# Reordering of the output projection and of the layer-norm transposes across the tensor, scalar and vector engines, with the matching weight rounding and residual schedule

A Trainium2 kernel in raw Bass, reviewed for correctness before it was run.

## The reference

~~~python
import jax
import jax.numpy as jnp
from jax import lax
import numpy as np
D_MODEL = 1024
BATCH = 1
SEQ = 256
DEPTH = 2
N_HEADS = 16
HEAD_DIM = D_MODEL // N_HEADS
ROPE_DIM = HEAD_DIM // 4
ROPE_THETA = 500000.0
NSA_KV_HEADS = 4
NSA_GROUP = N_HEADS // NSA_KV_HEADS
CMP_BLOCK = 32
CMP_STRIDE = 16
CMP_HIDDEN = 256
SEL_BLOCK = 64
SEL_TOPK = 16
WINDOW = 512
NSA_Q_CHUNK = 128
NSA_Q_DIM = N_HEADS * HEAD_DIM
NSA_KV_DIM = NSA_KV_HEADS * HEAD_DIM
NSA_IN = NSA_Q_DIM + 6 * NSA_KV_DIM + 3 * N_HEADS
MOBA_BLOCK = 256
MOBA_TOPK = 3
MOBA_Q_CHUNK = 64
D_FF = -(-8 * D_MODEL // (3 * 256)) * 256
ALPHA = (2 * DEPTH) ** 0.25
BETA = (8 * DEPTH) ** -0.25
N_NSA = (DEPTH + 1) // 2
N_MOBA = DEPTH // 2
LN_EPS = 1e-5
LARGE = 1e30
kernel_name = 'hybrid_nsa_moba_deepnorm'
def rope_partial(x, pos):
    inv = ROPE_THETA ** (-jnp.arange(0, ROPE_DIM, 2, dtype=jnp.float32) / ROPE_DIM)
    ang = pos.astype(jnp.float32)[..., None] * inv
    cos = jnp.cos(ang)[:, :, None, :]
    sin = jnp.sin(ang)[:, :, None, :]
    xr = x[..., :ROPE_DIM].astype(jnp.float32)
    x1, x2 = xr[..., :ROPE_DIM // 2], xr[..., ROPE_DIM // 2:]
    rot = jnp.concatenate([x1 * cos - x2 * sin, x2 * cos + x1 * sin], axis=-1).astype(x.dtype)
    return jnp.concatenate([rot, x[..., ROPE_DIM:]], axis=-1)
def masked_softmax(s, mask):
    return jax.nn.softmax(jnp.where(mask, s, -LARGE), axis=-1)
def layer_norm(x, g, b):
    xf = x.astype(jnp.float32)
    mu = jnp.mean(xf, axis=-1, keepdims=True)
    var = jnp.mean(jnp.square(xf - mu), axis=-1, keepdims=True)
    y = (xf - mu) * lax.rsqrt(var + LN_EPS)
    return (y * g + b).astype(x.dtype)
def compress(k, pos_emb, w1, w2):
    B, S, G, hd = k.shape
    n_cmp = (S - CMP_BLOCK) // CMP_STRIDE + 1
    idx = jnp.arange(n_cmp)[:, None] * CMP_STRIDE + jnp.arange(CMP_BLOCK)[None, :]
    blocks = k[:, idx] + pos_emb[None, None, :, None, :]
    blocks = blocks.transpose(0, 3, 1, 2, 4).reshape(B, G, n_cmp, CMP_BLOCK * hd)
    return jax.nn.gelu(blocks @ w1) @ w2
def nsa_mixer(h, pos, w_in, w_o, ck_pos, ck_w1, ck_w2, cv_pos, cv_w1, cv_w2):
    B, S, _ = h.shape
    G, R, hd, CH = NSA_KV_HEADS, NSA_GROUP, HEAD_DIM, NSA_Q_CHUNK
    proj = h @ w_in
    q = rope_partial(proj[..., :NSA_Q_DIM].reshape(B, S, N_HEADS, hd), pos).reshape(B, S, G, R, hd)
    kv = proj[..., NSA_Q_DIM:NSA_Q_DIM + 6 * NSA_KV_DIM].reshape(B, S, 6, G, hd)
    gates = jax.nn.sigmoid(proj[..., NSA_Q_DIM + 6 * NSA_KV_DIM:].astype(jnp.float32)).reshape(B, S, G, R, 3)
    k_cmp = rope_partial(kv[:, :, 0], pos)
    v_cmp = kv[:, :, 1]
    k_sel = rope_partial(kv[:, :, 2], pos)
    v_sel = kv[:, :, 3]
    k_win = rope_partial(kv[:, :, 4], pos)
    v_win = kv[:, :, 5]
    kc = compress(k_cmp, ck_pos, ck_w1, ck_w2)
    vc = compress(v_cmp, cv_pos, cv_w1, cv_w2)
    n_cmp = kc.shape[2]
    cmp_start = jnp.arange(n_cmp) * CMP_STRIDE
    cmp_end = cmp_start + CMP_BLOCK - 1
    n_sel = S // SEL_BLOCK
    n_top = min(SEL_TOPK, n_sel)
    sel_ids = jnp.arange(n_sel)
    sel_start = sel_ids * SEL_BLOCK
    lo = jnp.maximum(cmp_start[:, None], sel_start[None, :])
    hi = jnp.minimum(cmp_end[:, None], sel_start[None, :] + SEL_BLOCK - 1)
    overlap = jnp.clip(hi - lo + 1, 0, None).astype(jnp.float32) / CMP_STRIDE
    ks_blk = k_sel.reshape(B, n_sel, SEL_BLOCK, G, hd).transpose(0, 3, 1, 2, 4)
    vs_blk = v_sel.reshape(B, n_sel, SEL_BLOCK, G, hd).transpose(0, 3, 1, 2, 4)
    kw_pad = jnp.pad(k_win, ((0, 0), (WINDOW, 0), (0, 0), (0, 0)))
    vw_pad = jnp.pad(v_win, ((0, 0), (WINDOW, 0), (0, 0), (0, 0)))
    scale = HEAD_DIM ** -0.5
    b_ix = jnp.arange(B)[:, None, None, None]
    g_ix = jnp.arange(G)[None, :, None, None]
    def step(c):
        qs = c * CH
        tq = qs + jnp.arange(CH)
        qc = lax.dynamic_slice_in_dim(q, qs, CH, axis=1)
        gc = lax.dynamic_slice_in_dim(gates, qs, CH, axis=1)
        s = jnp.einsum('bqgrd,bgnd->bgrqn', qc, kc).astype(jnp.float32) * scale
        m = cmp_end[None, :] <= tq[:, None]
        p_cmp = masked_softmax(s, m) * jnp.any(m, axis=-1)[:, None]
        o_cmp = jnp.einsum('bgrqn,bgnd->bqgrd', p_cmp.astype(vc.dtype), vc)
        imp = jnp.einsum('bgrqn,nj->bgqj', p_cmp, overlap)
        blk = tq // SEL_BLOCK
        causal = sel_start[None, :] <= tq[:, None]
        forced = (sel_ids[None, :] == 0) | (sel_ids[None, :] == blk[:, None]) | (sel_ids[None, :] == blk[:, None] - 1)
        score = jnp.where(forced, LARGE, jnp.where(causal, imp, -LARGE))
        _, sel = lax.top_k(score, n_top)
        kg = ks_blk[b_ix, g_ix, sel].reshape(B, G, CH, n_top * SEL_BLOCK, hd)
        vg = vs_blk[b_ix, g_ix, sel].reshape(B, G, CH, n_top * SEL_BLOCK, hd)
        kpos = sel[..., None] * SEL_BLOCK + jnp.arange(SEL_BLOCK)
        msel = (kpos <= tq[:, None, None]).reshape(B, G, 1, CH, n_top * SEL_BLOCK)
        s = jnp.einsum('bqgrd,bgqkd->bgrqk', qc, kg).astype(jnp.float32) * scale
        p = masked_softmax(s, msel)
        o_sel = jnp.einsum('bgrqk,bgqkd->bqgrd', p.astype(vg.dtype), vg)
        kwc = lax.dynamic_slice_in_dim(kw_pad, qs, CH + WINDOW, axis=1)
        vwc = lax.dynamic_slice_in_dim(vw_pad, qs, CH + WINDOW, axis=1)
        kpos_w = qs - WINDOW + jnp.arange(CH + WINDOW)
        dist = tq[:, None] - kpos_w[None, :]
        mw = (kpos_w[None, :] >= 0) & (dist >= 0) & (dist < WINDOW)
        s = jnp.einsum('bqgrd,bkgd->bgrqk', qc, kwc).astype(jnp.float32) * scale
        p = masked_softmax(s, mw)
        o_win = jnp.einsum('bgrqk,bkgd->bqgrd', p.astype(vwc.dtype), vwc)
        o = gc[..., 0:1] * o_cmp + gc[..., 1:2] * o_sel + gc[..., 2:3] * o_win
        return o.reshape(B, CH, NSA_Q_DIM).astype(h.dtype)
    out = lax.map(step, jnp.arange(S // CH))
    out = out.transpose(1, 0, 2, 3).reshape(B, S, NSA_Q_DIM)
    return out @ w_o
def moba_mixer(h, pos, w_in, w_o):
    B, S, _ = h.shape
    H, hd, CH, BLK = N_HEADS, HEAD_DIM, MOBA_Q_CHUNK, MOBA_BLOCK
    proj = h @ w_in
    q = rope_partial(proj[..., :D_MODEL].reshape(B, S, H, hd), pos)
    k = rope_partial(proj[..., D_MODEL:2 * D_MODEL].reshape(B, S, H, hd), pos)
    v = proj[..., 2 * D_MODEL:].reshape(B, S, H, hd)
    n_blk = -(-S // BLK)
    pad = n_blk * BLK - S
    kb = jnp.pad(k, ((0, 0), (0, pad), (0, 0), (0, 0))).reshape(B, n_blk, BLK, H, hd).transpose(0, 3, 1, 2, 4)
    vb = jnp.pad(v, ((0, 0), (0, pad), (0, 0), (0, 0))).reshape(B, n_blk, BLK, H, hd).transpose(0, 3, 1, 2, 4)
    kmean = jnp.mean(kb.astype(jnp.float32), axis=3)
    k_eff = min(MOBA_TOPK, max(n_blk - 1, 1))
    scale = HEAD_DIM ** -0.5
    b_ix = jnp.arange(B)[:, None, None, None]
    h_ix = jnp.arange(H)[None, :, None, None]
    blk_ids = jnp.arange(n_blk)
    def step(c):
        qs = c * CH
        tq = qs + jnp.arange(CH)
        cur = qs // BLK
        qc = lax.dynamic_slice_in_dim(q, qs, CH, axis=1)
        gate = jnp.einsum('bqhd,bhnd->bhqn', qc.astype(jnp.float32), kmean)
        gate = jnp.where(blk_ids < cur, gate, -LARGE)
        _, sel = lax.top_k(gate, k_eff)
        valid = sel < cur
        kg = kb[b_ix, h_ix, sel].reshape(B, H, CH, k_eff * BLK, hd)
        vg = vb[b_ix, h_ix, sel].reshape(B, H, CH, k_eff * BLK, hd)
        msel = jnp.broadcast_to(valid[..., None], valid.shape + (BLK,)).reshape(B, H, CH, k_eff * BLK)
        k_own = lax.dynamic_index_in_dim(kb, cur, axis=2, keepdims=False)
        v_own = lax.dynamic_index_in_dim(vb, cur, axis=2, keepdims=False)
        own_pos = cur * BLK + jnp.arange(BLK)
        mown = jnp.broadcast_to(own_pos[None, :] <= tq[:, None], (B, H, CH, BLK))
        s_sel = jnp.einsum('bqhd,bhqkd->bhqk', qc, kg).astype(jnp.float32) * scale
        s_own = jnp.einsum('bqhd,bhkd->bhqk', qc, k_own).astype(jnp.float32) * scale
        p = masked_softmax(jnp.concatenate([s_sel, s_own], axis=-1), jnp.concatenate([msel, mown], axis=-1))
        p = p.astype(vg.dtype)
        o = (jnp.einsum('bhqk,bhqkd->bqhd', p[..., :k_eff * BLK], vg)
             + jnp.einsum('bhqk,bhkd->bqhd', p[..., k_eff * BLK:], v_own))
        return o.reshape(B, CH, D_MODEL).astype(h.dtype)
    out = lax.map(step, jnp.arange(S // CH))
    out = out.transpose(1, 0, 2, 3).reshape(B, S, D_MODEL)
    return out @ w_o
def swiglu(h, wg, wu, wd):
    return (jax.nn.silu(h @ wg) * (h @ wu)) @ wd
def setup_inputs(seed: int = 0) -> dict:
    key = jax.random.key(seed)
    ks = jax.random.split(key, 20)
    def nrm(k, shape, s):
        return jax.random.normal(k, shape, jnp.float32) * s
    x = nrm(ks[0], (BATCH, SEQ, D_MODEL), 1.0)
    positions = jnp.broadcast_to(jnp.arange(SEQ, dtype=jnp.int32)[None, :], (BATCH, SEQ))
    nsa_col = np.ones((NSA_IN,), np.float32)
    for m in (1, 3, 5):
        s0 = NSA_Q_DIM + m * NSA_KV_DIM
        nsa_col[s0:s0 + NSA_KV_DIM] = BETA
    nsa_w_in = nrm(ks[1], (N_NSA, D_MODEL, NSA_IN), D_MODEL ** -0.5) * jnp.asarray(nsa_col)
    nsa_w_o = nrm(ks[2], (N_NSA, NSA_Q_DIM, D_MODEL), BETA * NSA_Q_DIM ** -0.5)
    nsa_ck_pos = nrm(ks[3], (N_NSA, CMP_BLOCK, HEAD_DIM), 0.02)
    nsa_ck_w1 = nrm(ks[4], (N_NSA, CMP_BLOCK * HEAD_DIM, CMP_HIDDEN), (CMP_BLOCK * HEAD_DIM) ** -0.5)
    nsa_ck_w2 = nrm(ks[5], (N_NSA, CMP_HIDDEN, HEAD_DIM), CMP_HIDDEN ** -0.5)
    nsa_cv_pos = nrm(ks[6], (N_NSA, CMP_BLOCK, HEAD_DIM), 0.02)
    nsa_cv_w1 = nrm(ks[7], (N_NSA, CMP_BLOCK * HEAD_DIM, CMP_HIDDEN), (CMP_BLOCK * HEAD_DIM) ** -0.5)
    nsa_cv_w2 = nrm(ks[8], (N_NSA, CMP_HIDDEN, HEAD_DIM), CMP_HIDDEN ** -0.5)
    moba_col = np.ones((3 * D_MODEL,), np.float32)
    moba_col[2 * D_MODEL:] = BETA
    moba_w_in = nrm(ks[9], (N_MOBA, D_MODEL, 3 * D_MODEL), D_MODEL ** -0.5) * jnp.asarray(moba_col)
    moba_w_o = nrm(ks[10], (N_MOBA, D_MODEL, D_MODEL), BETA * D_MODEL ** -0.5)
    ffn_wg = nrm(ks[11], (DEPTH, D_MODEL, D_FF), D_MODEL ** -0.5)
    ffn_wu = nrm(ks[12], (DEPTH, D_MODEL, D_FF), D_MODEL ** -0.5)
    ffn_wd = nrm(ks[13], (DEPTH, D_FF, D_MODEL), BETA * D_FF ** -0.5)
    ln1_g = 1.0 + nrm(ks[14], (DEPTH, D_MODEL), 0.02)
    ln1_b = nrm(ks[15], (DEPTH, D_MODEL), 0.02)
    ln2_g = 1.0 + nrm(ks[16], (DEPTH, D_MODEL), 0.02)
    ln2_b = nrm(ks[17], (DEPTH, D_MODEL), 0.02)
    return {'x': x, 'positions': positions,
            'nsa_w_in': nsa_w_in, 'nsa_w_o': nsa_w_o,
            'nsa_ck_pos': nsa_ck_pos, 'nsa_ck_w1': nsa_ck_w1, 'nsa_ck_w2': nsa_ck_w2,
            'nsa_cv_pos': nsa_cv_pos, 'nsa_cv_w1': nsa_cv_w1, 'nsa_cv_w2': nsa_cv_w2,
            'moba_w_in': moba_w_in, 'moba_w_o': moba_w_o,
            'ffn_wg': ffn_wg, 'ffn_wu': ffn_wu, 'ffn_wd': ffn_wd,
            'ln1_g': ln1_g, 'ln1_b': ln1_b, 'ln2_g': ln2_g, 'ln2_b': ln2_b}
def reference(x, positions, nsa_w_in, nsa_w_o, nsa_ck_pos, nsa_ck_w1, nsa_ck_w2,
              nsa_cv_pos, nsa_cv_w1, nsa_cv_w2, moba_w_in, moba_w_o,
              ffn_wg, ffn_wu, ffn_wd, ln1_g, ln1_b, ln2_g, ln2_b):
    for i in range(DEPTH):
        j = i // 2
        if i % 2 == 0:
            a = nsa_mixer(x, positions, nsa_w_in[j], nsa_w_o[j], nsa_ck_pos[j], nsa_ck_w1[j],
                          nsa_ck_w2[j], nsa_cv_pos[j], nsa_cv_w1[j], nsa_cv_w2[j])
        else:
            a = moba_mixer(x, positions, moba_w_in[j], moba_w_o[j])
        x = layer_norm(ALPHA * x + a, ln1_g[i], ln1_b[i])
        f = swiglu(x, ffn_wg[i], ffn_wu[i], ffn_wd[i])
        x = layer_norm(ALPHA * x + f, ln2_g[i], ln2_b[i])
    return x
_drawn_inputs = setup_inputs
def setup_inputs(seed=0):
    import zlib
    import numpy as np
    out = dict(_drawn_inputs(seed))
    spreads = {}
    factors = {'nsa_ck_pos': 32.116, 'nsa_ck_w1': 5.706, 'nsa_ck_w2': 5.522, 'nsa_cv_pos': 28.62}
    for name, (base, spread) in spreads.items():
        noise = np.random.default_rng([zlib.crc32(name.encode()), seed]).standard_normal(out[name].shape)
        drawn = base * np.exp(spread * noise) if base else spread * noise
        out[name] = jnp.asarray(drawn.astype(out[name].dtype))
    for name, factor in factors.items():
        out[name] = (out[name] * factor).astype(out[name].dtype)
    return out
~~~

## The kernel before

This version passed the check below.

Parts that the change does not touch are left out, as marked.

~~~python
import math
from contextlib import ExitStack
import numpy as np
import concourse.bass as bass
from concourse import mybir
S = 256
D = 1024
HD = 64
NH = 16
KV = 4
HALF = 2
P = 128
KT = D // P
FF = 2816
FC = 256
NFC = FF // FC
CB = 32
CS = 16
NCMP = (S - CB) // CS + 1
HID = 256
ROPE = HD // 4
THETA = 500000.0
ALPHA = (2 * 2) ** 0.25
EPS = 1e-5
SCALE = HD ** -0.5
NEG = -1e30
UNIT = 2048
SLOTS = 3
NSA_CHUNKS = 5
MOBA_CHUNKS = 6
U_NSA = 0
U_WO0 = U_NSA + 2 * NSA_CHUNKS
U_FF0 = U_WO0 + 4
U_MOBA = U_FF0 + 3 * NFC
U_WO1 = U_MOBA + 2 * MOBA_CHUNKS
U_FF1 = U_WO1 + 4
UNITS = U_FF1 + 3 * NFC
NSA_JOBS = 16
MOBA_JOBS = 8
JOBS = NSA_JOBS + MOBA_JOBS
def build(nc, x_rows, x_cols, stream, w_gates, w1, w2, cpos, positions, norms, out):
# ... lines 42 to 45 left out
    ALU = mybir.AluOpType
    ACT = mybir.ActivationFunctionType
    AX = mybir.AxisListType
    with ExitStack() as ctx:
        def sb(name, shape, dt=f32):
            return ctx.enter_context(nc.sbuf_tensor(name, shape, dt))
        def sem(name):
            return ctx.enter_context(nc.semaphore(name))
# ... lines 54 to 113 left out
        ps = ctx.enter_context(nc.psum_tensor("ps", [P, 8, 512], f32))
# ... lines 115 to 172 left out
        SMALL = 6
# ... lines 174 to 181 left out
        NSA = dict(jobs=NSA_JOBS, job=nsa_job, j0=0, a0=A_X)
        MOBA = dict(jobs=MOBA_JOBS, job=moba_job, j0=NSA_JOBS, a0=A_N1)
        MOBA_BANKS = [0, 2, 0, 2, 6, 6]
        SUM_BANK = [0, 4, 0, 4]
# ... lines 186 to 199 left out
        def _(sp):
# ... lines 201 to 205 left out
            with sp.Fori(1, UNITS // SLOTS) as t:
                for s in range(SLOTS):
                    sp.wait_ge(lo_ready, (t - 1) * SLOTS + s + 1)
                    unit = stream[bass.ds(t * SLOTS + s, 1), :, :].rearrange("a p n -> (a p) n")
                    sp.dma_start(raw[:, s, :], unit).then_inc(raw_in[s], 16)
            for part in range(4):
                sp.wait_ge(x_ready, 12 + part + 1)
                half, at = part // 2, slice(512 * (part % 2), 512 * (part % 2 + 1))
                sp.dma_start(out[half, :, at], x[:, half, at]).then_inc(stored, 16)
            sp.wait_ge(stored, 16 * 4)
        @block.gpsimd
        def _(gp):
# ... lines 218 to 255 left out
            def roots(l):
# ... lines 257 to 262 left out
                if l < 3:
                    gp.wait_ge(x_ready, 4 * (l + 1))
                    load_gain(l + 1)
            load_gain(0)
# ... lines 267 to 275 left out
        def _(act):
# ... lines 277 to 285 left out
            def round_unit(s, arrived, used):
                act.wait_ge(raw_in[s], arrived)
                if used is not None:
                    act.wait_ge(w_used, used)
                copy(w_hi[:, s, :], raw[:, s, :]).then_inc(hi_ready, 1)
            def round_to(end):
                for u in range(units[0], end):
                    round_unit(u % SLOTS, 16 * (u // SLOTS + 1), u - SLOTS + 1 if u >= SLOTS else None)
# ... lines 294 to 299 left out
            def copy_set(k):
                act.wait_ge(turned, k + 1)
                if k == Q0:
                    act.wait_ge(consts, 2)
                copy(set_target(k, 0, HD), (win_ps if k == KW else set_ps)[0:HD]).then_inc(set_a, 1)
            def x_hi(half):
                act.wait_ge(xT_in[half], 16)
# ... lines 307 to 317 left out
            round_to(4)
            act.wait_ge(w_used, 2)
            copy(rows[:, 0, :, :], ps[:, 0:2, :]).then_inc(evac, 1)
            round_to(5)
            act.wait_ge(evac, 1)
            act.wait_ge(a_lo_ready, A_X)
            write_twice(0, 4, 8)
            act.wait_ge(roped, 1)
            write_twice(0, 0, 4).then_inc(twice_ready, 1)
            round_to(6)
            act.wait_ge(w_used, 4)
            copy(rows[:, 1, :, :], ps[:, 2:4, :], SCALE).then_inc(evac, 1)
            round_to(8)
            act.wait_ge(w_used, 6)
            copy(rows[:, 0, :, :], ps[:, 0:2, :], SCALE).then_inc(evac, 1)
            copy_set(Q0)
            round_to(9)
            act.wait_ge(hid_done, 1)
            for kv in range(2):
# ... lines 337 to 341 left out
            last.then_inc(hid_ready, 1)
            round_to(10)
            act.wait_ge(w_used, 8)
            copy(rows[:, 1, :, :], ps[:, 2:4, :]).then_inc(evac, 1)
            copy_set(Q1)
# ... lines 347 to 349 left out
            nc.scalar.activation(gates[:, :, :, :].rearrange("p h n c -> p h (n c)"),
                                 ps[:, 0, 0:96].rearrange("p (h n) -> p h n", h=HALF),
                                 ACT.Sigmoid).then_inc(gates_ready, 1)
            round_to(11)
            act.wait_ge(s_cmp_ready, 1)
            nc.scalar.activation(e_cmp[:, :, :, :], e_cmp[:, :, :, :], ACT.Exp).then_inc(e_cmp_ready, 1)
            round_to(12)
            act.wait_ge(e_cmpT_done, 1)
            copy(e_cmpT, ps[:, 0, :].rearrange("p (b h r) -> p b h r", b=2, h=HALF)).then_inc(e_cmpT_ready, 1)
            copy_set(KS)
            copy_set(KW)
            act.dma_start(x[:, :, :], x_rows).then_inc(x_in, 16)
            round_to(U_WO0 + 2)
            def attend(jobs, job, j0, a0, evacuate_values):
                def exp(i):
                    b = i % 2
# ... lines 366 to 381 left out
                exp(0)
                exp(1)
                evacuate_values()
                for i in range(jobs):
                    act.wait_ge(pT_done, j0 + i + 1)
                    if i >= 2:
                        act.wait_ge(pv_done, j0 + i - 1)
                    copy(probsT[:, i % 2, 0:512], ps[:, 4, :]).then_inc(pT_ready_a, 1)
                    if i >= 2 and job(i - 2)[4]:
                        outputs_hi(i - 2)
                    if i + 2 < jobs:
                        exp(i + 2)
                for i in range(jobs - 2, jobs):
                    if job(i)[4]:
                        outputs_hi(i)
            def norm_hi(l):
                for half in range(HALF):
                    for part in range(2):
                        act.wait_ge(xT_done, 4 * l + 2 * half + part + 1)
                        copy(a_hi[:, half, 4 * part:4 * part + 4, :],
                             ps[:, 4 - SUM_BANK[l] + 2 * half + part, :].rearrange("p (k r) -> p k r", k=4)
                             ).then_inc(a_hi_ready, 1)
            def ffn(u0, c0):
                last_chunk = NFC - 1
                def silu_of(c, whole):
                    act.wait_ge(w_used, whole)
                    nc.scalar.activation(silu[:, :, :], ps[:, 0:2, 0:FC], ACT.Silu).then_inc(silu_ready, 1)
                def hidden_hi(c):
                    act.wait_ge(hT_done, c0 + c + 1)
                    copy(last_hi[:, :, :, :] if c is last_chunk else h_hi[:, :, :, :], hT_ps).then_inc(h_hi_ready, 1)
                def round_in(c, j):
                    round_unit((u0 + j) % SLOTS, ((u0 + j) // SLOTS + 1) * 16 + c * 16, 3 * c + (u0 + j - 2))
                silu_of(0, u0 + 2)
                round_to(u0 + 4)
                hidden_hi(0)
                round_to(u0 + 5)
                with act.Fori(1, NFC - 1) as c:
                    round_in(c, 2)
# ... lines 420 to 424 left out
                c = last_chunk
                round_to(u0 + 3 * c + 3)
                silu_of(c, u0 + 3 * c + 1)
                round_to(min(UNITS, u0 + 3 * c + 4))
                hidden_hi(c)
                round_to(min(UNITS, u0 + 3 * c + 5))
            def nsa_values():
                act.wait_ge(w_used, U_WO0)
                act.wait_ge(v_zero, 1)
                copy(values[:, :, 0:1024].rearrange("p h (n t d) -> p h n t d", t=2, d=HD)[:, :, :, 1, :],
                     ps[:, 6:8, :].rearrange("p h (n d) -> p h n d", d=HD)).then_inc(evac, 1)
            def moba_values(n):
                act.wait_ge(w_used, U_MOBA + 2 * (4 + n) + 2)
                tiles = values[:, :, 768 * n:768 * (n + 1)].rearrange("p h (t c) -> p h t c", c=192)
                sums_of = ps[:, 6:8, :].rearrange("p h (t j d) -> p h t j d", j=2, d=HD)
                for j in range(2):
                    last = copy(tiles[:, :, :, 128 * j:128 * j + HD], sums_of[:, :, :, j, :])
                last.then_inc(evac, 1)
            attend(**NSA, evacuate_values=nsa_values)
            round_to(U_FF0 + 3)
            norm_hi(0)
            ffn(U_FF0, 0)
            round_to(U_MOBA + 3)
            norm_hi(1)
            for n in range(MOBA_CHUNKS - 1):
                if 2 <= n:
                    copy_set(MQ0 + n - 2)
                round_to(min(U_MOBA + 2 * n + 4, U_WO1 + 2))
                act.wait_ge(w_used, U_MOBA + 2 * n + 2)
                b = n % 2
                if n in (2, 3):
                    act.wait_ge(turned, MQ0 + n - 1)
                if n < 4:
                    copy(rows[:, b, :, :], ps[:, 2 * b:2 * b + 2, :], SCALE if n < 2 else 1.0).then_inc(evac, 1)
                else:
                    act.wait_ge(v_zero, 2)
                    moba_values(0)
                round_to(min(U_MOBA + 2 * n + 5, U_WO1 + 2))
            copy_set(MK1)
            round_to(U_WO1 + 2)
            attend(**MOBA, evacuate_values=lambda: moba_values(1))
            round_to(U_FF1 + 3)
            norm_hi(2)
            ffn(U_FF1, NFC)
        @block.vector
        def _(dve):
            steps = [0]
            units = [0]
            def link(ins):
                steps[0] += 1
                ins.then_inc(v_step, 1)
                dve.wait_ge(v_step, steps[0])
            def step(ins):
                steps[0] += 1
                ins.then_inc(v_step, 1)
                return steps[0]
            def minus(dst, a, b):
                return nc.vector.tensor_tensor(dst, a, b, ALU.subtract)
            def rest_of_unit(s, rounded):
                dve.wait_ge(hi_ready, rounded)
                minus(w_lo[:, s, :], raw[:, s, :], w_hi[:, s, :].bitcast(f32)).then_inc(lo_ready, 1)
            def rest_to(end):
                for u in range(units[0], end):
                    rest_of_unit(u % SLOTS, u + 1)
# ... lines 489 to 500 left out
            def copy_set(k):
                dve.wait_ge(turned, k + 1)
                nc.vector.tensor_copy(set_target(k, HD, P), (win_ps if k == KW else set_ps)[HD:P]).then_inc(set_v, 1)
            def x_lo(half):
                dve.wait_ge(a_hi_ready, half + 1)
                minus(a_lo[:, half, :, :].rearrange("p k r -> p (k r)"), x_cols_raw[:, half, :],
                      a_hi[:, half, :, :].rearrange("p k r -> p (k r)").bitcast(f32)).then_inc(a_lo_ready, 1)
            x_lo(0)
            rest_to(2)
            x_lo(1)
            dve.wait_ge(small_in, 16 * SMALL)
# ... lines 512 to 517 left out
            ROUND = 1.5 * 2.0 ** 23
            link(nc.vector.tensor_scalar(ang[:, 1], ang[:, 1], ROUND, None, ALU.add))
            link(nc.vector.tensor_scalar(ang[:, 1], ang[:, 1], ROUND, None, ALU.subtract))
            C1 = 6.28125
            C2 = float(np.floor((2 * math.pi - C1) * 2 ** 20) / 2 ** 20)
# ... lines 523 to 526 left out
            LIMIT = 3.1415925
            nc.vector.tensor_scalar(ang[:, 1], ang[:, 0], LIMIT, -LIMIT, ALU.min, ALU.max).then_inc(angles_ready, 1)
            rest_to(3)
            dve.wait_ge(wg_hi_ready, 1)
            minus(wg_lo[:, :, :], wg_raw[:, :, :], wg_hi[:, :, :].bitcast(f32)).then_inc(wg_lo_ready, 1)
            dve.wait_ge(sincos_ready, 1)
            nc.vector.tensor_copy(cos2[:, :, 0:8], ang[:, 2, :, 8:16])
            nc.vector.tensor_copy(cos2[:, :, 8:16], ang[:, 2, :, 8:16])
            nc.vector.tensor_scalar(sin2[:, :, 0:8], ang[:, 2, :, 0:8], -1.0, None, ALU.mult)
            link(nc.vector.tensor_copy(sin2[:, :, 8:16], ang[:, 2, :, 0:8]))
            rest_to(4)
            rotate(0, 1, 1, KV)
            rest_to(6)
            rotate(1, 2, 2, 8)
            for kv, k in ((0, KC), (1, VC)):
# ... lines 542 to 591 left out
            rest_to(12)
            def attend(jobs, job, j0, a0):
                def row_maxima(i):
                    b = i % 2
# ... lines 596 to 602 left out
                def scale_probs(i):
# ... lines 604 to 609 left out
                    for half in range(HALF):
                        keys = P * (half + 1)
                        for h in range(2):
                            at = slice(2 * P * half + h * keys, 2 * P * half + (h + 1) * keys)
                            last = nc.vector.tensor_scalar(probs[:, i % 2, at], probs[:, i % 2, at],
                                                           coef[:, j0 + i, half, h:h + 1], None, ALU.mult)
                    last.then_inc(p_scaled, 1)
                def outputs_lo(i):
                    t = job(i)[0]
                    dve.wait_ge(a_hi_ready, a0 + t + 1)
                    minus(a_lo[:, :, t, :], out_ps(t), a_hi[:, :, t, :].bitcast(f32)).then_inc(a_lo_ready, 1)
                row_maxima(0)
                row_maxima(1)
                scale_probs(0)
                for i in range(jobs):
# ... lines 625 to 630 left out
                    if i + 1 < jobs:
                        scale_probs(i + 1)
                    if i >= 2 and job(i - 2)[4]:
                        outputs_lo(i - 2)
                for i in range(jobs - 2, jobs):
                    if job(i)[4]:
                        outputs_lo(i)
            def norm(l, u, a0):
                def quarter_sums(half, part):
                    if half == 1 and (part == 1 or l % 2 == 0):
                        dve.wait_ge(w_used, u - 1 + part)
                    else:
                        dve.wait_ge(sums_done, 5 * (l // 2) + 2 * (l % 2) + 2 * half + part + 1)
                def add_residual(half, part):
                    at = slice(512 * part, 512 * (part + 1))
                    quarter_sums(half, part)
                    return step(nc.vector.scalar_tensor_tensor(x[:, half, at], x[:, half, at], ALPHA,
                                                               ps[:, SUM_BANK[l] + 2 * half + part, :], ALU.mult, ALU.add))
                def statistics(half):
                    for part in range(2):
# ... lines 651 to 655 left out
                def finish(half):
# ... lines 657 to 662 left out
                    for part in range(2):
                        at = slice(512 * part, 512 * (part + 1))
                        nc.vector.scalar_tensor_tensor(x[:, half, at], x[:, half, at], rstd[:, l, half:half + 1],
                                                       gain[:, 1, at], ALU.mult, ALU.add).then_inc(x_ready, 1)
                def columns_lo(half, part):
                    dve.wait_ge(a_hi_ready, a0 + 2 * half + part + 1)
                    minus(a_lo[:, half, 4 * part:4 * part + 4, :],
                          ps[:, 4 - SUM_BANK[l] + 2 * half + part, :].rearrange("p (k r) -> p k r", k=4),
                          a_hi[:, half, 4 * part:4 * part + 4, :].bitcast(f32)).then_inc(a_lo_ready, 1)
                dve.wait_ge(gain_in, 32 * (l + 1))
                if l == 0:
                    dve.wait_ge(x_in, 16)
                statistics(0)
                finish(0)
                if l < 3:
                    columns_lo(0, 0)
                    rest_to(u + 2)
                    columns_lo(0, 1)
                statistics(1)
                finish(1)
                if l < 3:
                    columns_lo(1, 0)
                    columns_lo(1, 1)
            def ffn(u0, c0):
                last_chunk = NFC - 1
                def hidden(c):
                    dve.wait_ge(silu_ready, c0 + c + 1)
                    nc.vector.tensor_tensor(h_rows[:, :, :], silu[:, :, :], ps[:, 0:2, FC:2 * FC],
                                            ALU.mult).then_inc(h_ready, 1)
                def hidden_lo(c):
                    dve.wait_ge(h_hi_ready, c0 + c + 1)
                    hi, lo = (last_hi[:, :, :, :], last_lo[:, :, :, :]) if c is last_chunk else (h_hi[:, :, :, :], h_lo[:, :, :, :])
                    minus(lo, hT_ps, hi.bitcast(f32)).then_inc(h_lo_ready, 1)
                def rest_in(c, j):
                    rest_of_unit((u0 + j) % SLOTS, 3 * c + (u0 + j + 1))
                hidden(0)
                rest_to(u0 + 4)
                hidden_lo(0)
                rest_to(u0 + 5)
                with dve.Fori(1, NFC - 1) as c:
                    rest_in(c, 2)
                    hidden(c)
                    rest_in(c, 3)
                    hidden_lo(c)
                    rest_in(c, 4)
                units[0] = u0 + 3 * (NFC - 1) + 2
                c = last_chunk
                rest_to(u0 + 3 * c + 3)
                hidden(c)
                rest_to(min(UNITS, u0 + 3 * c + 4))
                hidden_lo(c)
            attend(**NSA)
            rest_to(U_FF0 + 1)
            norm(0, U_FF0, A_O0)
            rest_to(U_FF0 + 3)
            ffn(U_FF0, 0)
            rest_to(U_MOBA + 1)
            norm(1, U_MOBA, A_N0)
            rest_to(U_MOBA + 3)
            for n in range(MOBA_CHUNKS - 1):
                if 2 <= n:
                    copy_set(MQ0 + n - 2)
                rest_to(min(U_MOBA + 2 * n + 4, U_WO1 + 2))
                if n < 4:
                    rotate(n % 2, NSA_CHUNKS + n + 1, NSA_CHUNKS - 1 + n + 1, 8)
                rest_to(min(U_MOBA + 2 * n + 5, U_WO1 + 2))
            copy_set(MK1)
            rest_to(U_WO1 + 2)
            attend(**MOBA)
            rest_to(U_FF1 + 1)
            norm(2, U_FF1, A_O1)
            rest_to(U_FF1 + 3)
            ffn(U_FF1, NFC)
            norm(3, UNITS, None)
        @block.tensor
        def _(pe):
            def product(dst, hi, lo, m_hi, m_lo, start, stop):
                nc.tensor.matmul(dst, hi, m_hi, start=start, stop=False)
                nc.tensor.matmul(dst, hi, m_lo, start=False, stop=False)
                return nc.tensor.matmul(dst, lo, m_hi, start=False, stop=stop)
            def rows_by_weights(u, unit, half, bank):
                s = u % SLOTS
                for k in range(4):
                    at = slice(512 * k, 512 * (k + 1))
                    kt = 4 * unit + k
                    last = product(ps[:, bank, :], a_hi[:, half, kt, :], a_lo[:, half, kt, :],
                                   w_hi[:, s, at], w_lo[:, s, at], start=kt == 0, stop=kt == KT - 1)
                return last
            def chunk(u, banks, count=None, last_use=True):
                for unit in range(2):
                    pe.wait_ge(lo_ready, (u if count is None else count) + unit + 1)
                    for half in range(HALF):
                        last = rows_by_weights(u + unit, unit, half, banks[half])
                    last.then_inc(w_used, 1)
            def half_chunk(u, unit):
                pe.wait_ge(lo_ready, u + unit + 1)
                for half in range(HALF):
                    last = rows_by_weights(u + unit, unit, half, 6 + half)
                last.then_inc(w_used, 1)
            def first_chunk(u, ready, l):
                for half in range(HALF):
                    if l is not None:
                        for part in range(2):
                            pe.wait_ge(x_ready, 4 * l + 2 * half + part + 1)
                            for k in range(4 * part, 4 * part + 4):
                                at = 512 * (4 - SUM_BANK[l]) + 1024 * half + P * k
                                last = nc.tensor.transpose(acc_flat[:, at:at + P], x[:, half, P * k:P * (k + 1)], ident[:, :])
                            last.then_inc(xT_done, 1)
                    for unit in range(2):
                        if l is None:
                            pe.wait_ge(a_lo_ready, half + 1)
                        else:
                            pe.wait_ge(a_lo_ready, ready + 2 * half + unit + 1)
                        pe.wait_ge(lo_ready, u + unit + 1)
                        last = rows_by_weights(u + unit, unit, half, half)
                        if half == 1:
                            last.then_inc(w_used, 1)
            def set_free(k):
                if k > Q0:
                    pe.wait_ge(set_a, k - 2)
                pe.wait_ge(set_v, k)
            def turn_rows(k, b):
                for t in range(4):
                    for half in range(HALF):
                        last = nc.tensor.transpose(set_ps[:, t, P * half:P * (half + 1)],
                                                   rows[:, b, half, P * t:P * (t + 1)], ident[:, :])
                last.then_inc(turned, 1)
            def turn_twice(g0, dst):
                for g in range(KV):
                    for half in range(HALF):
                        last = nc.tensor.transpose(dst[:, g, P * half:P * (half + 1)],
                                                   twice[:, half, g0 + g, :, :].rearrange("p t d -> p (t d)"), ident[:, :])
                last.then_inc(turned, 1)
            first_chunk(0, 0, None)
            chunk(2, (2, 3))
            pe.wait_ge(consts, 1)
# ... lines 799 to 807 left out
            for kv in range(2):
                for m in range(2):
                    at = (2 * kv + m) * 64
                    for j in range(CS):
                        last = nc.tensor.matmul(ps[:, 6, at:at + KV * NCMP], w1_sb[:, kv, j, P * m:P * (m + 1)],
                                                blocks[:, kv, j, :, :].rearrange("p g n -> p (g n)"),
                                                start=j == 0, stop=j == CS - 1)
# ... lines 815 to 822 left out
            for m in range(2):
                nc.tensor.matmul(ps[:, 1, 0:64], w2k_sb[:, m, :, :].rearrange("p t d -> p (t d)"),
                                 hidT[:, 0, m, :, :].rearrange("p g n -> p (g n)"), start=m == 0, stop=m == 1)
            for hb in range(2):
                for m in range(2):
                    last = nc.tensor.matmul(ps[:, 1, 64 * (hb + 1):64 * (hb + 2)], hid_rep[:, m, hb, :], w2v_sb[:, m, :],
                                            start=m == 0, stop=m == 1)
            last.then_inc(kv_cmp_done, 1)
# ... lines 831 to 839 left out
            for half in range(HALF):
                for t in range(8):
                    at = 256 * half + 32 * t
                    last = nc.tensor.matmul(ps[:, 1, at:at + 32], qT[:, t, P * half:P * (half + 1)],
                                            kcz[:, t // 2, :, :].rearrange("p t n -> p (t n)"), start=True, stop=True)
            last.then_inc(s_cmp_done, 1)
# ... lines 846 to 859 left out
            def scores(job, j0, i):
# ... lines 861 to 864 left out
                for half in range(HALF):
                    keys = P * (half + 1)
                    dst = ps[:, 2 - 2 * half + b, 0:2 * keys]
                    nc.tensor.matmul(dst, qT[:, q, P * half:P * (half + 1)], kz[:, k, :, 0:keys],
                                     start=True, stop=False)
                    last = nc.tensor.matmul(dst.rearrange("p (h k) -> p h k", h=2)[:, :, keys - P:keys],
                                            ident_b[:, :], causal[:, :, :], start=False, stop=True)
                last.then_inc(s_ready, 1)
            def turn_probs(i_all):
# ... lines 874 to 878 left out
                for h in range(2):
                    for half in range(HALF):
                        at = 256 * half + h * P * (half + 1)
                        nc.tensor.transpose(acc_flat[:, 2048 + P * (2 * h + half):2048 + P * (2 * h + half + 1)],
                                            probs[:, b, at:at + P], ident[:, :])
                for h in range(2):
                    at = 256 + h * S + P
                    last = nc.tensor.transpose(acc_flat[:, 2560 + P * h:2560 + P * (h + 1)], probs[:, b, at:at + P], ident[:, :])
                last.then_inc(pT_done, 1)
            def weigh_values(job, j0, i, a0):
                t, _, cols, first, last_one = job(i)
                b = i % 2
                pe.wait_ge(pT_ready_a, j0 + i + 1)
                pe.wait_ge(pT_ready_v, j0 + i + 1)
                if t >= 2 and first:
                    pe.wait_ge(a_lo_ready, a0 + t - 1)
                dst = ps[:, 6 + t % 2, 0:S]
                if j0 == 0 and first:
                    nc.tensor.matmul(dst, vcz[:, t // 4, 2 * (t % 4):2 * (t % 4) + 2, :].rearrange("p n d -> p (n d)"),
                                     e_cmpT[:, t // 4, :, :].rearrange("p h r -> p (h r)"), start=True, stop=False)
                for h in range(2):
                    c = slice(cols[h], cols[h] + P)
                    nc.tensor.matmul(dst, values[:, 0, c], probsT[:, b, S * h:S * (h + 1)],
                                     start=j0 > 0 and h == 0, stop=False)
                    last = nc.tensor.matmul(dst[:, P:S], values[:, 1, c], probsT[:, b, 512 + P * h:512 + P * (h + 1)],
                                            start=False, stop=last_one and h == 1)
                last.then_inc(pv_done, 1)
            def attend(jobs, job, j0, a0, u):
                for i in range(jobs):
                    if i + 2 < jobs:
                        scores(job, j0, i + 2)
                    else:
                        if i == jobs - 2:
                            pe.wait_ge(lo_ready, u + 1)
                            pe.wait_ge(a_lo_ready, a0 + 4)
                            pe.wait_ge(p_ready, j0 + jobs)
                        half = i - (jobs - 2)
                        last = rows_by_weights(u, 0, half, 2 * half)
                        if half == 1:
                            last.then_inc(w_used, 1)
                    turn_probs(j0 + i)
                    if i == 1:
                        pe.wait_ge(evac, NSA_CHUNKS + (MOBA_CHUNKS if j0 > 0 else 0))
                        if j0 == 0:
                            pe.wait_ge(e_cmpT_ready, 1)
                    if i >= 1:
                        weigh_values(job, j0, i - 1, a0)
                weigh_values(job, j0, jobs - 1, a0)
            def output_weights(u, a0):
                pe.wait_ge(lo_ready, u + 2)
                for half in range(HALF):
                    last = rows_by_weights(u + 1, 0, half, 2 * half + 1)
                last.then_inc(w_used, 1)
                pe.wait_ge(a_lo_ready, a0 + 8)
                for half in range(HALF):
                    for c in range(2):
                        pe.wait_ge(lo_ready, u + c + 3)
                        last = rows_by_weights(u + 2 + c, 1, half, 2 * half + c)
                        last.then_inc(w_used if half == 1 else sums_done, 1)
            def ffn(u0, c0, ready, l):
                def down_part(s, half, k, hi, lo, start, stop, c):
                    at = slice(1024 * k + 512 * c, 1024 * k + 512 * (c + 1))
                    return product(ps[:, 4 + 2 * half + c, :], hi[:, half, k, :], lo[:, half, k, :],
                                   w_hi[:, s, at], w_lo[:, s, at], start=start, stop=stop)
                def down(s, start):
                    for half in range(HALF):
                        for k in range(2):
                            for c in range(2):
                                last = down_part(s, half, k, h_hi, h_lo, start and k == 0, False, c)
                    last.then_inc(w_used, 1)
                def turn_hidden(c):
                    pe.wait_ge(h_ready, c0 + c + 1)
                    for half in range(HALF):
                        for t in range(2):
                            last = nc.tensor.transpose(hT_ps[:, half, t, :], h_rows[:, half, P * t:P * (t + 1)], ident[:, :])
                    last.then_inc(hT_done, 1)
                def step(c, start=False):
                    chunk(u0 + 2, (0, 1), count=3 * c + (u0 - 1))
                    pe.wait_ge(h_lo_ready, c0 + c)
                    pe.wait_ge(lo_ready, 3 * c + (u0 + 2))
                    down((u0 + 1) % SLOTS, start)
                    turn_hidden(c)
# ... lines 961 to 968 left out
                pe.wait_ge(h_lo_ready, c0 + c)
                pe.wait_ge(lo_ready, u0 + 3 * c + 2)
                for cols in range(2):
                    down_part(s_before, 0, 0, h_hi, h_lo, False, False, cols)
                turn_hidden(c)
                for cols in range(2):
                    down_part(s_before, 0, 1, h_hi, h_lo, False, False, cols)
                pe.wait_ge(h_lo_ready, c0 + NFC)
                pe.wait_ge(lo_ready, u0 + 3 * NFC)
                for cols in range(2):
                    for k in range(2):
                        last = down_part(s_last, 0, k, last_hi, last_lo, False, k == 1, cols)
                    last.then_inc(sums_done, 1)
                for k in range(2):
                    for cols in range(2):
                        last = down_part(s_before, 1, k, h_hi, h_lo, False, False, cols)
                last.then_inc(w_used, 1)
                for cols in range(2):
                    for k in range(2):
                        last = down_part(s_last, 1, k, last_hi, last_lo, False, k == 1, cols)
                    last.then_inc(sums_done if cols == 0 else w_used, 1)
            pe.wait_ge(e_cmpT_ready, 1)
            pe.wait_ge(set_a, KW - 1)
            pe.wait_ge(set_v, KW + 1)
            scores(nsa_job, 0, 0)
            scores(nsa_job, 0, 1)
            half_chunk(8, 1)
            attend(**NSA, u=U_WO0)
            output_weights(U_WO0, A_X)
            ffn(U_FF0, 0, A_O0, 0)
            for n in range(MOBA_CHUNKS - 1):
                if n == 0:
                    first_chunk(U_MOBA, A_N0, 1)
                else:
                    if n >= 2:
                        pe.wait_ge(evac, NSA_CHUNKS + n - 1)
                    b = MOBA_BANKS[n]
                    chunk(U_MOBA + 2 * n, (b, b + 1))
                if 1 <= n:
                    pe.wait_ge(roped, NSA_CHUNKS - 1 + n)
                    set_free(MQ0 + n - 1)
                    turn_rows(MQ0 + n - 1, (n - 1) % 2)
            scores(moba_job, NSA_JOBS, 0)
            scores(moba_job, NSA_JOBS, 1)
            pe.wait_ge(evac, NSA_CHUNKS + 5)
            chunk(U_MOBA + 2 * 5, (6, 7))
            set_free(MK1 + 1)
            attend(**MOBA, u=U_WO1)
            output_weights(U_WO1, A_N1)
            ffn(U_FF1, NFC, A_O1, 2)
def _unit(block):
    return block.reshape(-1, P, block.shape[-1]).transpose(1, 0, 2).reshape(P, -1)
def _columns(w, lo, hi):
    return [_unit(w[512 * i:512 * (i + 1), lo:hi]) for i in range(2)]
def _output(w):
    cols = [_columns(w, 512 * c, 512 * (c + 1)) for c in range(2)]
    return [cols[c][tiles] for tiles in range(2) for c in range(2)]
def _network(wg, wu, wd):
    units = []
    for c in range(NFC):
        at = slice(FC * c, FC * (c + 1))
        units += _columns(np.concatenate([wg[:, at], wu[:, at]], axis=1), 0, 2 * FC)
        if c > 0:
            units.append(_unit(wd[FC * (c - 1):FC * c]))
    units.append(_unit(wd[FC * (NFC - 1):]))
    return units
def kernel(x, positions, nsa_w_in, nsa_w_o, nsa_ck_pos, nsa_ck_w1, nsa_ck_w2, nsa_cv_pos, nsa_cv_w1, nsa_cv_w2,
           moba_w_in, moba_w_o, ffn_wg, ffn_wu, ffn_wd, ln1_g, ln1_b, ln2_g, ln2_b):
    import concourse.bacc as bacc
    from concourse.bass_utils import run_bass_kernel_spmd
    a = {k: np.asarray(v) for k, v in locals().items() if k not in ("bacc", "run_bass_kernel_spmd")}
    w_in, w_moba = a["nsa_w_in"][0], a["moba_w_in"][0]
    kv = NH * HD
# ... lines 1042 to 1068 left out
    for name, value in arrays.items():
        arrays[name] = np.ascontiguousarray(value)
        ins[name] = nc.dram_tensor(name, arrays[name].shape, mybir.dt.from_np(arrays[name].dtype),
                                   kind="ExternalInput").ap()
    out = nc.dram_tensor("out", [HALF, P, D], mybir.dt.float32, kind="ExternalOutput").ap()
# ... lines 1074 to 1078 left out
~~~

## The change

The change shortens the tensor engine's idle time around each layer norm. The output projection now finishes all of half 0 before half 1, so the vector engine can normalise half 0 while half 1 is still being multiplied. The transposes of the normalised half 0 move into the tail of the preceding projection or FFN through a shared `turn_x`. The rounding of upcoming weight units and their residuals is placed around the norm steps, so that neither engine stalls early on a slot that frees late.

~~~diff
--- before.py
+++ after.py
@@ -393,15 +393,18 @@
                         exp(i + 2)
                 for i in range(jobs - 2, jobs):
                     if job(i)[4]:
                         outputs_hi(i)
-            def norm_hi(l):
+            def norm_hi(l, u):
+                round_to(u + 2)
                 for half in range(HALF):
                     for part in range(2):
                         act.wait_ge(xT_done, 4 * l + 2 * half + part + 1)
                         copy(a_hi[:, half, 4 * part:4 * part + 4, :],
                              ps[:, 4 - SUM_BANK[l] + 2 * half + part, :].rearrange("p (k r) -> p k r", k=4)
                              ).then_inc(a_hi_ready, 1)
+                    if half == 0:
+                        round_to(u + 3)
             def ffn(u0, c0):
                 last_chunk = NFC - 1
                 def silu_of(c, whole):
                     act.wait_ge(w_used, whole)
@@ -440,13 +443,11 @@
                 for j in range(2):
                     last = copy(tiles[:, :, :, 128 * j:128 * j + HD], sums_of[:, :, :, j, :])
                 last.then_inc(evac, 1)
             attend(**NSA, evacuate_values=nsa_values)
-            round_to(U_FF0 + 3)
-            norm_hi(0)
+            norm_hi(0, U_FF0)
             ffn(U_FF0, 0)
-            round_to(U_MOBA + 3)
-            norm_hi(1)
+            norm_hi(1, U_MOBA)
             for n in range(MOBA_CHUNKS - 1):
                 if 2 <= n:
                     copy_set(MQ0 + n - 2)
                 round_to(min(U_MOBA + 2 * n + 4, U_WO1 + 2))
@@ -462,10 +463,9 @@
                 round_to(min(U_MOBA + 2 * n + 5, U_WO1 + 2))
             copy_set(MK1)
             round_to(U_WO1 + 2)
             attend(**MOBA, evacuate_values=lambda: moba_values(1))
-            round_to(U_FF1 + 3)
-            norm_hi(2)
+            norm_hi(2, U_FF1)
             ffn(U_FF1, NFC)
         @block.vector
         def _(dve):
             steps = [0]
@@ -674,8 +674,9 @@
                     dve.wait_ge(x_in, 16)
                 statistics(0)
                 finish(0)
                 if l < 3:
+                    rest_to(u + 1 if l % 2 == 0 else u + 2)
                     columns_lo(0, 0)
                     rest_to(u + 2)
                     columns_lo(0, 1)
                 statistics(1)
@@ -711,9 +712,8 @@
                 hidden(c)
                 rest_to(min(UNITS, u0 + 3 * c + 4))
                 hidden_lo(c)
             attend(**NSA)
-            rest_to(U_FF0 + 1)
             norm(0, U_FF0, A_O0)
             rest_to(U_FF0 + 3)
             ffn(U_FF0, 0)
             rest_to(U_MOBA + 1)
@@ -728,9 +728,8 @@
                 rest_to(min(U_MOBA + 2 * n + 5, U_WO1 + 2))
             copy_set(MK1)
             rest_to(U_WO1 + 2)
             attend(**MOBA)
-            rest_to(U_FF1 + 1)
             norm(2, U_FF1, A_O1)
             rest_to(U_FF1 + 3)
             ffn(U_FF1, NFC)
             norm(3, UNITS, None)
@@ -758,17 +757,19 @@
                 pe.wait_ge(lo_ready, u + unit + 1)
                 for half in range(HALF):
                     last = rows_by_weights(u + unit, unit, half, 6 + half)
                 last.then_inc(w_used, 1)
+            def turn_x(l, half):
+                for part in range(2):
+                    pe.wait_ge(x_ready, 4 * l + 2 * half + part + 1)
+                    for k in range(4 * part, 4 * part + 4):
+                        at = 512 * (4 - SUM_BANK[l]) + 1024 * half + P * k
+                        last = nc.tensor.transpose(acc_flat[:, at:at + P], x[:, half, P * k:P * (k + 1)], ident[:, :])
+                    last.then_inc(xT_done, 1)
             def first_chunk(u, ready, l):
                 for half in range(HALF):
-                    if l is not None:
-                        for part in range(2):
-                            pe.wait_ge(x_ready, 4 * l + 2 * half + part + 1)
-                            for k in range(4 * part, 4 * part + 4):
-                                at = 512 * (4 - SUM_BANK[l]) + 1024 * half + P * k
-                                last = nc.tensor.transpose(acc_flat[:, at:at + P], x[:, half, P * k:P * (k + 1)], ident[:, :])
-                            last.then_inc(xT_done, 1)
+                    if l is not None and half == 1:
+                        turn_x(l, half)
                     for unit in range(2):
                         if l is None:
                             pe.wait_ge(a_lo_ready, half + 1)
                         else:
@@ -923,19 +924,21 @@
                             pe.wait_ge(e_cmpT_ready, 1)
                     if i >= 1:
                         weigh_values(job, j0, i - 1, a0)
                 weigh_values(job, j0, jobs - 1, a0)
-            def output_weights(u, a0):
-                pe.wait_ge(lo_ready, u + 2)
+            def output_weights(u, a0, l):
                 for half in range(HALF):
-                    last = rows_by_weights(u + 1, 0, half, 2 * half + 1)
-                last.then_inc(w_used, 1)
-                pe.wait_ge(a_lo_ready, a0 + 8)
-                for half in range(HALF):
-                    for c in range(2):
-                        pe.wait_ge(lo_ready, u + c + 3)
-                        last = rows_by_weights(u + 2 + c, 1, half, 2 * half + c)
-                        last.then_inc(w_used if half == 1 else sums_done, 1)
+                    for unit, tiles, c in ((1, 0, 1), (2, 1, 0), (3, 1, 1)):
+                        pe.wait_ge(lo_ready, u + unit + 1)
+                        if unit == 2:
+                            pe.wait_ge(a_lo_ready, a0 + 8)
+                        if unit == 3 and half == 1:
+                            turn_x(l, 0)
+                        last = rows_by_weights(u + unit, tiles, half, 2 * half + c)
+                        if half == 1:
+                            last.then_inc(w_used, 1)
+                        elif unit > 1:
+                            last.then_inc(sums_done, 1)
             def ffn(u0, c0, ready, l):
                 def down_part(s, half, k, hi, lo, start, stop, c):
                     at = slice(1024 * k + 512 * c, 1024 * k + 512 * (c + 1))
                     return product(ps[:, 4 + 2 * half + c, :], hi[:, half, k, :], lo[:, half, k, :],
@@ -983,8 +986,10 @@
                     for cols in range(2):
                         last = down_part(s_before, 1, k, h_hi, h_lo, False, False, cols)
                 last.then_inc(w_used, 1)
                 for cols in range(2):
+                    if cols == 1 and l + 1 < 3:
+                        turn_x(l + 1, 0)
                     for k in range(2):
                         last = down_part(s_last, 1, k, last_hi, last_lo, False, k == 1, cols)
                     last.then_inc(sums_done if cols == 0 else w_used, 1)
             pe.wait_ge(e_cmpT_ready, 1)
@@ -993,9 +998,9 @@
             scores(nsa_job, 0, 0)
             scores(nsa_job, 0, 1)
             half_chunk(8, 1)
             attend(**NSA, u=U_WO0)
-            output_weights(U_WO0, A_X)
+            output_weights(U_WO0, A_X, 0)
             ffn(U_FF0, 0, A_O0, 0)
             for n in range(MOBA_CHUNKS - 1):
                 if n == 0:
                     first_chunk(U_MOBA, A_N0, 1)
@@ -1013,9 +1018,9 @@
             pe.wait_ge(evac, NSA_CHUNKS + 5)
             chunk(U_MOBA + 2 * 5, (6, 7))
             set_free(MK1 + 1)
             attend(**MOBA, u=U_WO1)
-            output_weights(U_WO1, A_N1)
+            output_weights(U_WO1, A_N1, 2)
             ffn(U_FF1, NFC, A_O1, 2)
 def _unit(block):
     return block.reshape(-1, P, block.shape[-1]).transpose(1, 0, 2).reshape(P, -1)
 def _columns(w, lo, hi):
~~~

## The check

The check is the build for the chip, then a run in the instruction-level simulator with its race detector on. The run must end, and the outputs must be finite and agree with the reference within bounds. The ways it can end:

A. it passes
B. a data race: two accesses to the same memory (SBUF, PSUM or DRAM) that nothing orders, a PSUM bank conflict among them
C. a semaphore race: a wait that different increments can meet, or an increment or clear that is not ordered with a wait and can change what the wait sees
D. deadlock or hang: instructions wait on each other for ever, whether the build finds the cycle, the simulator stops, or the run times out
E. NaN or inf turns up in an output or on the way
F. wrong values: finite, but they differ from the reference by more than the check allows
G. a read of memory that was never written or still holds another tile's data, or an access out of bounds
H. the build refuses the kernel: no space, an operand or instruction that the hardware rules do not allow, or a check of the builder such as low-precision accumulation
I. the chip stops the program with an error

## The review, before the run

**Unit numbers.** `U_WO0`=10, `U_FF0`=14, `U_MOBA`=47, `U_WO1`=59, `U_FF1`=63, `UNITS`=96, with three slots. `lo_ready` counts finished `w_lo` residuals, and the shown code raises it only in the vector engine's `rest_of_unit`. Unit n may be rounded once `w_used` >= n-2.

**Least trusted place: the vector engine between `attend(**NSA)` and `norm(0, ...)`.**
- Before attention the vector engine runs `rest_to(12)`, so units 0 to 11 are done and `lo_ready` is 12.
- The old code then ran `rest_to(U_FF0 + 1)`, that is `rest_to(15)`, covering units 12, 13 and 14.
- That line did more than prepare FFN unit 14. It also supplied output-projection units 12 and 13.
- The change deletes it and puts `rest_to(u + 1 if l % 2 == 0 else u + 2)` after `finish(0)`.
- `norm` starts with `statistics(0)`, which needs the residual sum. `quarter_sums(0, 0)` waits for `sums_done` >= 5*0+0+0+0+1 = 1.

**What the tensor engine needs to raise `sums_done`.** In the new `output_weights(10, A_X, 0)`:
- Half 0, unit 11 waits for `lo_ready` >= 12, which is met. It writes bank 1 and raises nothing.
- Half 0, unit 12 waits for `lo_ready` >= 13. Only after this product comes the first `last.then_inc(sums_done, 1)`.

The vector engine waits for `sums_done` 1 before it can compute residual 12. The tensor engine waits for `lo_ready` 13 before it can raise `sums_done`. This is a cycle.

**Could a left-out line compute residual 12 earlier?**
- The vector engine's attention loop hides six lines. The `pT_done` wait, the `pv_done` guard and wait, the `probsT` copy, and a guarded `row_maxima(i + 2)` fill them.
- The scalar engine stops at `round_to(U_WO0 + 2)`, unit 11, before its own attention. Its visible loop body rounds nothing, and unit 12 is rounded only in `norm_hi`, after the loop.
- A residual of unit 12 inside the vector engine's loop would therefore wait on a scalar engine that still needs that loop's results.
- The visible end of the vector engine's `attend` is only `outputs_lo`.
- The left-out body of `statistics` is unchanged, and the old call before `norm` already covered these units.

**State of the other engines.** The scalar engine rounds 12 (`w_used` >= 10) and 13 (>= 11), then stops at 14. That unit needs `w_used` >= 12, while unit 11 is now released only in half 1. The loader stops at unit 15, which needs `lo_ready` >= 13. Nothing breaks the cycle. MOBA repeats it: `rest_to(61)`, then `norm(2, ...)` needs `sums_done` 6, which needs `lo_ready` 62.

**Checked and found sound:**
- Holding units 11, 12 and 13 through half 0 fits three slots. Unit 13 takes unit 10's slot, which attention has released.
- `w_used` still rises once per unit in unit order, and `sums_done` still rises twice per projection, so the counts used by `norm` hold.
- `turn_x(0, 0)` writes banks 4 and 5 and is gated by `x_ready`. The remaining projection product uses bank 3.
- `turn_x(1, 0)` in the first FFN writes banks 0 and 1, while the last down product uses bank 7.
- Unit 13's half 1 runs after `turn_x`. The scalar engine rounds only to `u + 2` before half 0's columns, and unit 15 needs `w_used` 13, raised before `turn_x`. This part adds no cycle.
- For `l == 1`, `rest_to(U_MOBA + 1)` stays. Unit 48 needs `w_used` 46, raised after the `s_before` products and before `turn_x`.
- Shapes, dtypes and accumulation flags are unchanged. Bank 0 and bank 2 sums still start in attention, banks 1 and 3 on unit 11.

No changed access before the stall lacks an ordering wait, so a race report ahead of it is unlikely.

Chances: A 3%, B 2%, C 1%, D 92%, E 0.5%, F 0.5%, G 0.5%, H 0.5%, I 0%.

Forecast: D.

## The result

The version deadlocked.

~~~text
DeadlockException: Deadlock detected!
simulate(): machine quiescent with 17 timeline(s) still parked — deadlock:
  core 0 I-1146: parked on SemWait { wait: SyncWait { sync_type: semaphore, id: 152, ant_name: Some("sums_done"), wait_mode: sem_ge_imm, wait_value: Some(1), wait_reg: None }, receive_overhead_ns: 7 }
  core 0 I-1148: parked on DeviceAcquire { device: Engine { engine: DVE, component: WAIT_STAGE }, role: OTHER, parts: DeviceParts { mask: 65535, mode: 0 } }
  core 0 I-1150: parked on DeviceAcquire { device: Engine { engine: DVE, component: WAIT_STAGE }, role: OTHER, parts: DeviceParts { mask: 65535, mode: 0 } }
  core 0 I-1152: parked on DeviceAcquire { device: Engine { engine: DVE, component: WAIT_STAGE }, role: OTHER, parts: DeviceParts { mask: 65535, mode: 0 } }
  core 0 I-1154: parked on DeviceAcquire { device: Engine { engine: DVE, component: WAIT_STAGE }, role: OTHER, parts: DeviceParts { mask: 65535, mode: 0 } }
  core 0 I-1156: parked on DeviceAcquire { device: Engine { engine: DVE, component: WAIT_STAGE }, role: OTHER, parts: DeviceParts { mask: 65535, mode: 0 } }
  core 0 I-1157: parked on DeviceAcquire { device: Engine { engine: DVE, component: WAIT_STAGE }, role: OTHER, parts: DeviceParts { mask: 65535, mode: 0 } }
  core 0 I-1159: parked on DeviceAcquire { device: Engine { engine: DVE, component: WAIT_STAGE }, role: OTHER, parts: DeviceParts { mask: 65535, mode: 0 } }
  core 0 I-160: parked on SemWait { wait: SyncWait { sync_type: semaphore, id: 153, ant_name: Some("var_ready"), wait_mode: sem_ge_imm, wait_value: Some(1), wait_reg: None }, receive_overhead_ns: 35 }
  core 0 I-162: parked on DeviceAcquire { device: Engine { engine: Pool, component: WAIT_STAGE }, role: OTHER, parts: DeviceParts { mask: 65535, mode: 0 } }
  core 0 I-164: parked on DeviceAcquire { device: Engine { engine: Pool, component: WAIT_STAGE }, role: OTHER, parts: DeviceParts { mask: 65535, mode: 0 } }
  core 0 I-166: parked on DeviceAcquire { device: Engine { engine: Pool, component: WAIT_STAGE }, role: OTHER, parts: DeviceParts { mask: 65535, mode: 0 } }
  core 0 I-168: parked on DeviceAcquire { device: Engine { engine: Pool, component: WAIT_STAGE }, role: OTHER, parts: DeviceParts { mask: 65535, mode: 0 } }
  core 0 I-2433: parked on SemWait { wait: SyncWait { sync_type: semaphore, id: 104, ant_name: Some("lo_ready"), wait_mode: sem_ge_imm, wait_value: Some(13), wait_reg: None }, receive_overhead_ns: 12 }
[cut]
~~~

## The repair

A later version passed the same check. Against the failing version:

~~~diff
--- before.py
+++ after.py
@@ -707,34 +707,36 @@
                     hidden_lo(c)
                     rest_in(c, 4)
                 units[0] = u0 + 3 * (NFC - 1) + 2
                 c = last_chunk
                 rest_to(u0 + 3 * c + 3)
                 hidden(c)
                 rest_to(min(UNITS, u0 + 3 * c + 4))
                 hidden_lo(c)
             attend(**NSA)
+            rest_to(U_FF0)
             norm(0, U_FF0, A_O0)
             rest_to(U_FF0 + 3)
             ffn(U_FF0, 0)
             rest_to(U_MOBA + 1)
             norm(1, U_MOBA, A_N0)
             rest_to(U_MOBA + 3)
             for n in range(MOBA_CHUNKS - 1):
                 if 2 <= n:
                     copy_set(MQ0 + n - 2)
                 rest_to(min(U_MOBA + 2 * n + 4, U_WO1 + 2))
                 if n < 4:
                     rotate(n % 2, NSA_CHUNKS + n + 1, NSA_CHUNKS - 1 + n + 1, 8)
                 rest_to(min(U_MOBA + 2 * n + 5, U_WO1 + 2))
             copy_set(MK1)
             rest_to(U_WO1 + 2)
             attend(**MOBA)
+            rest_to(U_FF1)
             norm(2, U_FF1, A_O1)
             rest_to(U_FF1 + 3)
             ffn(U_FF1, NFC)
             norm(3, UNITS, None)
         @block.tensor
         def _(pe):
             def product(dst, hi, lo, m_hi, m_lo, start, stop):
                 nc.tensor.matmul(dst, hi, m_hi, start=start, stop=False)
                 nc.tensor.matmul(dst, hi, m_lo, start=False, stop=False)
~~~

## Which parts matter

Each of these was run through the same check:

- only the part of the repair at lines 716 to 716 (from `norm(0, U_FF0, A_O0)`) of the failing version: deadlocked, as before
- only the part of the repair at lines 732 to 732 (from `norm(2, U_FF1, A_O1)`) of the failing version: deadlocked, as before

## Why

**The fault.** The change deletes `rest_to(U_FF0 + 1)` before `norm(0, U_FF0, A_O0)` and `rest_to(U_FF1 + 1)` before `norm(2, U_FF1, A_O1)`. Its replacement, `rest_to(u + 1 if l % 2 == 0 else u + 2)`, stands inside `norm`, after `statistics(0)` and `finish(0)`. The deleted calls had also made the residuals of the last two output-projection units. The new place is too late for those.

**Code order, first layer** (`U_WO0` = 10, `U_FF0` = 14).
- Vector engine: `rest_to(12)` before attention leaves `lo_ready` at 12. Then come `attend(**NSA)`, then `norm`, where `quarter_sums(0, 0)` waits for `sums_done` >= 5*0 + 0 + 0 + 0 + 1 = 1. The residual of unit 12, which raises `lo_ready` to 13, stands after that wait.
- Tensor engine: `output_weights(U_WO0, A_X, 0)` does half 0, unit 11 with `lo_ready` 12 and raises nothing. For unit 12 it runs `pe.wait_ge(lo_ready, u + unit + 1)` with 10 + 2 + 1 = 13. The first `last.then_inc(sums_done, 1)` stands after that wait.

So the vector engine waits for `sums_done` 1, which the tensor engine raises only after `lo_ready` 13. The vector engine itself raises that only after `sums_done` 1.

**The message.** It shows both ends: `sums_done` with `wait_value: Some(1)`, and `lo_ready` with `wait_value: Some(13)`. The other DVE entries queue in the wait stage behind the first. The `var_ready` wait and the Pool entries fit a consequence, since the statistics never run; the line that raises `var_ready` is left out.

**The other engines** do not break the cycle. The scalar engine can round 12 and 13 (`w_used` 10 and 11), then needs `w_used` 12 for unit 14. The loader needs `lo_ready` 13 to fetch unit 15.

**The second layer** has the same cycle. `rest_to(U_WO1 + 2)` leaves `lo_ready` at 61, `norm(2, ...)` waits for `sums_done` 6 and the tensor engine waits for `lo_ready` 62. The first layer raises `sums_done` five times (two in the projection, three in the FFN), so the sixth is the first of this projection.

**The repair.** `rest_to(U_FF0)` and `rest_to(U_FF1)` make residuals 12 and 13, and 61 and 62, before `norm` waits. They are a cure. Those units need only `w_used` values that attention's own use of unit 10 (or 59) reaches, so nothing later is required. Half 0 of the projection can then finish.

Each line alone still deadlocked, so both are needed. That agrees with one cycle per layer. Unit 14 (or 63) stays with the call inside `norm`. Restoring the old `+ 1` calls should also break the cycle, because unit 11's half 1 becomes reachable; not run.

The new product order in `output_weights`, `turn_x` and `norm_hi` are untouched by the repair. By trace, the old product order with the same deletion would have met the same cycle; not run.

**Not settled.** The message names no engine for the `lo_ready` 13 wait. The loader also needs 13, but its value depends on `t`, while the printed wait is an immediate, which fits the tensor engine. Three of the 17 parked timelines are cut, and the messages of the single-part runs are not shown.

## On a chip

It would do harm on a chip: the vector and tensor engines would wait on each other's semaphore for ever and the execution would time out. This rests on the code's semaphore order and on the Trainium skill's "Debugging Trainium Hangs", which lists an unsatisfiable set of semaphore waits as a cause of kernel hangs. No chip run is shown.

## The review in hindsight

The review found the fault, and the two waits it named are the two in the tool's message. The deciding step was to ask what the deleted line had done beyond its apparent purpose: "It also supplied output-projection units 12 and 13." It then placed the replacement after `statistics(0)` and put numbers on both sides, `sums_done` 1 against `lo_ready` 13. It also predicted the second cycle, `sums_done` 6 against `lo_ready` 62, and the single-part runs agree that one of the repair's two lines alone is not enough.

There is one small flaw. It said of the six left-out lines in the vector engine's loop that certain waits, a copy and a guarded call "fill them". Nothing printed shows that. The stronger support was its next point: unit 12's residual needs the scalar engine's rounding, and the first printed call that rounds it comes after the scalar engine's attention loop. The unchanged status of those lines, with the old call still covering unit 12 afterwards, pointed the same way.

## What to carry to other kernels

When a "run up to unit n" call is moved or deleted, list every unit it covered, not just the last one, and find who waits for each. If the call moves past a semaphore wait, check whether the engine that raises that semaphore needs one of those units first. Repeat the check for every layer that uses the same pattern: here adding only one of the repair's two calls still deadlocked.
